# A change to a kernel

A Trainium2 kernel in raw Bass. Each change is traced through the code before it is run; then its result is given, and at the end why.

## The inputs

From the reference program:

~~~python
D_MODEL = 1024
BATCH = 1
SEQ = 256
DEPTH = 2
N_EVEN = (DEPTH + 1) // 2
N_ODD = DEPTH // 2
EPS = 1e-6
GM_GROUPS = 4
GM_CH = D_MODEL // 8
GM_WIDTH = GM_GROUPS * GM_CH
GM_CHUNK = 128
POOL_WINDOWS = (2, 4, 8, 16)
POOL_GROUPS = len(POOL_WINDOWS)
POOL_CH = D_MODEL // 8
POOL_WIDTH = POOL_GROUPS * POOL_CH
POOL_MAXW = max(POOL_WINDOWS)
EVEN_IN = 2 * GM_WIDTH + POOL_WIDTH
EVEN_MIX = GM_WIDTH + POOL_WIDTH
DA_HEADS = D_MODEL // 128
DA_QK_DIM = 64
DA_V_DIM = 2 * DA_QK_DIM
DA_Q_WIDTH = DA_HEADS * 2 * DA_QK_DIM
DA_V_WIDTH = DA_HEADS * DA_V_DIM
ODD_IN = 2 * DA_Q_WIDTH + DA_V_WIDTH
Q_BLOCK = 128
ROPE_THETA = 10000.0
PEER_HEADS = 8
PEER_NKEYS = 128
PEER_EXPERTS = PEER_NKEYS * PEER_NKEYS
PEER_QDIM = 256
PEER_HALF = PEER_QDIM // 2
PEER_TOPK = 16
PEER_TOKEN_BLOCK = 128
DEPTH_2 = 1
N_MEM = 256
D_MIX = D_MODEL
HEAD_DIM = 64
RET_WIDTH = D_MIX // 2
RWKV_WIDTH = D_MIX - RET_WIDTH
RET_HEADS = RET_WIDTH // HEAD_DIM
RWKV_HEADS = RWKV_WIDTH // HEAD_DIM
def setup_inputs(seed=0):
    out = dict(first_inputs(seed))
    for name, value in second_inputs(seed + 1).items():
        if name != "x":
            out[name + "_2"] = value
    return out
def setup_inputs(seed=0):
    import zlib
    import numpy as np
    out = dict(_drawn_inputs(seed))
    spreads = {}
    factors = {'norm_mix': 3.981,
     'norm_ffn': 3.41,
     'ev_g_v': 8.0,
     'ev_b_s': 7.454,
     'ev_pool_scale': 6.049,
     'od_lam_q1': 8.0,
     'od_g_sub': 7.06,
     'ret_gn_w_2': 2.876,
     'ret_gn_b_2': 7.042,
     'rwkv_w_up_2': 8.0,
     'rwkv_a0_2': 3.865,
     'rwkv_a_up_2': 3.745,
     'rwkv_k_k_2': 3.352,
     'rwkv_k_a_2': 2.755,
     'rwkv_gn_w_2': 3.26,
     'rwkv_gn_b_2': 7.379,
     'norm_xattn_2': 8.0,
     'norm_mem_2': 7.089,
     'norm_mlp_2': 5.928}
    for name, (base, spread) in spreads.items():
        noise = np.random.default_rng([zlib.crc32(name.encode()), seed]).standard_normal(out[name].shape)
        drawn = base * np.exp(spread * noise) if base else spread * noise
        out[name] = __import__('jax').numpy.asarray(drawn.astype(out[name].dtype))
    for name, factor in factors.items():
        out[name] = (out[name] * factor).astype(out[name].dtype)
    return out
~~~

## The kernel

This version passes the check below. Parts that the changes do not touch are left out, as marked.

~~~python
import math
import numpy as np
import concourse.bass as bass
from concourse import mybir
F32 = mybir.dt.float32
F32R = mybir.dt.float32r
I32 = mybir.dt.int32
U32 = mybir.dt.uint32
ALU = mybir.AluOpType
ACT = mybir.ActivationFunctionType
AX_X = mybir.AxisListType.X
P = 128
# ... lines 13 to 15 left out
TT = T // P
BANK = 512
RING = 4
HEADS, TOPK, KEYS = 8, 16, 128
# ... lines 20 to 23 left out
LOWEST = -3.0e38
# ... lines 25 to 29 left out
def shape_constants():
# ... lines 31 to 42 left out
    parts = [
        ("ident", eye), ("ones", np.ones((P, P))), ("half_ones", same_half), ("rot", rot),
        ("iota", np.tile(p, (P, 1))), ("iota16", np.tile(np.arange(16), (P, 1))),
# ... lines 46 to 50 left out
    at = 0
# ... lines 52 to 60 left out
    diag = np.where(t <= s, 0.0, LOWEST).astype(np.float32)
# ... lines 62 to 75 left out
    before = (s < t) & chunk_same
# ... lines 77 to 87 left out
        self.sem = nc.alloc_semaphore(name)
# ... lines 89 to 105 left out
class Picks:
    def __init__(self, sb):
        self.top = sb("pick_top", [P, TT, 2, TOPK])
        self.at = sb("pick_at", [P, TT, 2, TOPK], U32)
        self.at_f = sb("pick_at_f", [P, TT, 2, TOPK])
        self.sums = sb("pick_sums", [P, TT, TOPK, TOPK])
        self.best = sb("pick_best", [P, TT, TOPK])
        self.place = sb("pick_place", [P, TT, TOPK], U32)
        self.digit = sb("pick_digit", [P, 2, TT, TOPK], U32)
        self.digit_f = sb("pick_digit_f", [P, 2, TT, TOPK])
        self.chosen = sb("pick_chosen", [P, 2, TT, HEADS * TOPK])
        self.expo = sb("pick_expo", [P, TT, HEADS, TOPK])
        self.total = sb("pick_total", [P, TT * HEADS])
        self.by_pick = sb("by_pick", [P, 3, T])
SCORES_AT = 112 * T
class Core:
    def __init__(self, nc, dram):
# ... lines 123 to 151 left out
        self.pick = Picks(sb)
# ... lines 153 to 160 left out
    def c(self, name):
        a, b = CONST[name]
        return self.const[:, a:b]
# ... lines 164 to 167 left out
        for _ in range(count):
# ... lines 169 to 173 left out
    def load_tile(self, sp, seg, n, slot):
        sp.wait_ge(self.sig("tiles_used").sem, n + (seg.first + 1))
        sp.dma_start(self.raw[:, slot, :], seg.tiles[n]).then_inc(self.sig(f"slot{slot}_loaded").sem, 16)
    def first_tiles(self, sp, k):
        if k < len(self.segments):
            for slot in range(RING):
                self.load_tile(sp, self.segments[k], slot, slot)
    def stream(self, sp, seg, k):
        if seg.count > RING:
            with sp.Fori(1, seg.count // RING) as g:
                for slot in range(RING):
                    self.load_tile(sp, seg, g * RING + slot, slot)
# ... lines 186 to 190 left out
    def make_high(self, act, seg, n, slot):
        act.wait_ge(self.sig(f"slot{slot}_loaded").sem, n * (16 // RING) + 16 * (seg.first // RING + 1))
        self.nc.scalar.activation(self.high[:, slot, :], self.raw[:, slot, :], ACT.Identity) \
            .then_inc(self.sig("high_ready").sem, 1)
    def make_low(self, eng, seg, n, slot):
        eng.wait_ge(self.sig("high_ready").sem, n + (seg.first + slot + 1))
        eng.tensor_tensor(self.low[:, slot, :], self.raw[:, slot, :], self.high[:, slot, :].bitcast(F32), ALU.subtract) \
            .then_inc(self.sig(f"low{slot}_ready").sem, 1)
    def wait_turn(self, pe, seg, turn, slot):
        pe.wait_ge(self.sig(f"low{slot}_ready").sem, turn + (seg.first // RING + 1))
    def first_parts(self, eng, kind):
        seg = self.segments[self.next_segment]
        for slot in range(RING - 1):
            if kind == "high":
                self.make_high(eng, seg, 0, slot)
            elif slot % 2 == (kind == "odd lows"):
                self.make_low(eng, seg, 0, slot)
    def paced(self, eng, seg, per_turn, ahead, make, finish, every=1, prepared=False):
        turns = seg.count // per_turn
        if not prepared:
            for n in range(ahead):
                make(0, n)
        def turn(i, last):
            for t in range(per_turn):
                if (t + 1) % every == 0:
                    finish(i, t)
                if not (last and t + ahead >= per_turn):
                    make(i, t + ahead)
# ... lines 219 to 222 left out
    def norm(self, src, gain, shift, scaled, dst=None):
# ... lines 224 to 227 left out
        sums = self.bank[4][:, 0:T]
# ... lines 229 to 231 left out
        def low(eng, k):
            eng.wait_ge(rounded.sem, rounded.at(k + 1))
            high = self.h_high[:, k, :].bitcast(F32)
            if shift is None:
                eng.tensor_tensor(self.h_low[:, k, :], scaled[:, k, :], high, ALU.subtract)
            else:
                eng.scalar_tensor_tensor(out=self.h_low[:, k, :], in0=scaled[:, k, :], scalar=shift[:, k:k + 1], in1=high,
                                         op0=ALU.add, op1=ALU.subtract)
        with nc.Block() as block:
# ... lines 241 to 260 left out
            def _(pe):
                for k in (0, 1, 5, 6, 7, 2, 3, 4):
# ... lines 263 to 268 left out
                    mm = nc.tensor.matmul(sums, self.c("ones"), scaled[:, k, :], start=(k == 0), stop=(k == 4))
# ... lines 270 to 272 left out
            def _(act):
# ... lines 274 to 277 left out
                nc.scalar.activation(root, sums, ACT.Sqrt, bias=self.c("eps"), scale=1.0 / D).then_inc(rooted.sem, 1)
# ... lines 279 to 285 left out
                def _(pool):
                    self.first_parts(pool, "odd lows")
                    for k in pool_lows:
                        low(pool, k)
# ... lines 290 to 294 left out
    def split(self, src, high, low):
        nc, rounded = self.nc, self.sig("norm_rounded")
        pairs = src.shape[1] // 2
        with nc.Block() as block:
            @block.scalar
            def _(act):
                self.first_parts(act, "high")
                for n in range(pairs):
                    nc.scalar.activation(high[:, 2 * n:2 * n + 2, :], src[:, 2 * n:2 * n + 2, :], ACT.Identity).then_inc(rounded.sem, 1)
            @block.vector
            def _(dve):
                self.first_parts(dve, "even lows")
                for n in range(pairs):
                    dve.wait_ge(rounded.sem, rounded.at(n + 1))
                    nc.vector.tensor_tensor(low[:, 2 * n:2 * n + 2, :], src[:, 2 * n:2 * n + 2, :],
                                            high[:, 2 * n:2 * n + 2, :].bitcast(F32), ALU.subtract)
            @block.gpsimd
            def _(pool):
                self.first_parts(pool, "odd lows")
            @block.tensor
            def _(pe):
                self.keep_warm(3)
        rounded.close(pairs)
    def product(self, out, slot, rhs, k, start, stop):
        high, low = self.high[:, slot, k * P:(k + 1) * P], self.low[:, slot, k * P:(k + 1) * P]
# ... lines 320 to 324 left out
    def linear(self, engine, take, groups=1, rhs=None, loads=()):
# ... lines 326 to 328 left out
        seg, k = self.take_segment()
        blocks = seg.count // groups
        per_turn = RING * groups
        with nc.Block() as block:
            @block.sync
            def _(sp):
                for dst, name in loads:
                    sp.dma_start(dst, self.dram[name]).then_inc(loaded.sem, 16)
                self.stream(sp, seg, k)
                if loads:
                    sp.wait_ge(loaded.sem, loaded.at(16 * len(loads)))
            @block.tensor
            def _(pe):
                with pe.Fori(0, blocks // RING) as turn:
                    for b in range(RING):
                        pe.wait_ge(free.sem, turn * RING + free.at(b + 1 - RING))
                        for g in range(groups):
                            slot = (b * groups + g) % RING
                            pe.wait_ge(sig(f"low{slot}_ready").sem,
                                       turn * groups + ((b * groups + g) // RING + seg.first // RING + 1))
                            for c in range(KB):
                                x = (rhs_high[:, g * KB + c, :], rhs_low[:, g * KB + c, :])
                                mm = self.product(self.bank[b][:, 0:T], slot, x, c, g + c == 0, g == groups - 1 and c == KB - 1)
# ... lines 352 to 360 left out
            def make_low(eng, slots):
                def make(i, t):
                    if t % RING in slots:
                        self.make_low(eng, seg, i * per_turn + (t - t % RING), t % RING)
                return make
            nothing = lambda i, t: None
            @block.scalar
            def _(act):
                self.paced(act, seg, per_turn, RING - 1, make_high(act), take_out(act) if engine == "scalar" else nothing, groups,
                           prepared=True)
            @block.vector
            def _(dve):
                self.paced(dve, seg, per_turn, RING - 1, make_low(dve, (0, 2)), take_out(dve) if engine == "vector" else nothing, groups,
                           prepared=True)
            @block.gpsimd
            def _(pool):
                self.paced(pool, seg, per_turn, RING - 1, make_low(pool, (1, 3)), nothing, prepared=True)
# ... lines 378 to 414 left out
        link(nc.vector.scalar_tensor_tensor(out=core.gain[:, 2 * layer + which, :], in0=scale, scalar=1.0,
                                            in1=core.col(f"{name}{layer}"), op0=ALU.add, op1=ALU.mult))
def setup(core):
# ... lines 418 to 433 left out
    with nc.Block() as block:
        @block.sync
        def _(sp):
            with sp.Fori(0, chunks // 4) as turn:
                for b in range(4):
                    sp.wait_ge(used.sem, turn * 4 + used.at(b + 1))
                    sp.dma_start(buffers[b], tiles[turn * 4 + b]).then_inc(sig(f"chunk{b}_loaded").sem, 16)
            core.first_tiles(sp, 0)
# ... lines 442 to 473 left out
        def _(dve):
# ... lines 475 to 484 left out
            def angles(which, quarter):
# ... lines 486 to 490 left out
                link(nc.vector.tensor_scalar(turns, turns, ROUND, None, ALU.subtract))
# ... lines 492 to 500 left out
            def partial(n):
# ... lines 502 to 505 left out
                link(nc.vector.tensor_tensor(weighed, last, core.silu[:].unsqueeze(2).to_broadcast([P, KB, P]), ALU.mult))
                nc.vector.tensor_reduce(partials[:, n % 2, :], weighed.rearrange("p c n -> p n c"), AX_X, ALU.add) \
# ... lines 508 to 534 left out
    for n, block in enumerate(src):
# ... lines 536 to 538 left out
def token_major(core, jobs):
# ... lines 540 to 542 left out
    for src, dst in jobs:
        blocks = src.shape[1]
        for t in range(TT):
# ... lines 546 to 549 left out
        def _(pe):
            for n, (src, dst, t, b) in enumerate(groups):
                if n >= 4:
                    pe.wait_ge(kept.sem, kept.at(n - 3))
                transposes(core, pe, [src[:, b + i, t * P:(t + 1) * P] for i in range(4)], [core.bank[n % 4]], turned)
        @block.scalar
        def _(act):
            for n, (src, dst, t, b) in enumerate(groups):
                act.wait_ge(turned.sem, turned.at(n + 1))
                nc.scalar.activation(dst[:, t, b * P:(b + 4) * P], core.bank[n % 4][:], ACT.Identity).then_inc(kept.sem, 1)
    turned.close(len(groups))
    kept.close(len(groups))
def even_mixer(core):
# ... lines 563 to 578 left out
    with nc.Block() as block:
        @block.sync
        def _(sp):
            n[0] = core.load(sp, [(spatial, "ev_w_s"), (bias, "ev_b_s"), (inv_count, "inv_count"),
                                    (w_pool, "ev_w_pool"), (mask, "even_mask")])
# ... lines 584 to 596 left out
        def _(act):
            nc.scalar.activation(v, v, ACT.Gelu).then_inc(gelus.sem, 1)
            nc.scalar.activation(u, u, ACT.Gelu)
            act.wait_ge(vars_.sem, vars_.at(1))
            nc.scalar.activation(root, var, ACT.Sqrt, bias=core.c("eps"), scale=1.0 / 512).then_inc(rooted.sem, 1)
        @block.vector
        def _(dve):
            link = Chain(step, dve)
            dve.wait_ge(means.sem, means.at(1))
            link(nc.vector.scalar_tensor_tensor(out=centred, in0=mean.unsqueeze(1).to_broadcast(wide), scalar=-1.0 / 512,
# ... lines 607 to 619 left out
            link(nc.vector.tensor_tensor(pooled, pooled, p, ALU.subtract))
            link(nc.vector.tensor_tensor(spatial, spatial, mask.unsqueeze(1).to_broadcast([P, 4, P]), ALU.mult))
            dve.wait_ge(rooted.sem, rooted.at(1))
            link(nc.vector.reciprocal(root, root))
            link(nc.vector.tensor_tensor(centred, centred, root.unsqueeze(1).to_broadcast(wide), ALU.mult))
# ... lines 625 to 631 left out
    with nc.Block() as block:
        @block.tensor
        def _(pe):
            for t in range(TT):
                for g in range(4):
                    mm = nc.tensor.matmul(core.bank[t][:, g * P:(g + 1) * P], tokens[:, t, g * P:(g + 1) * P],
                                          spatial[:, g, :], start=True, stop=True)
                mm.then_inc(mixed.sem, 1)
            for g in range(4):
                mm = nc.tensor.matmul(core.bank[4 + g][:, 0:T], w_pool[:, g, :], pooled[:, g, :], start=True, stop=True)
                mm.then_inc(pools.sem, 1)
        @block.vector
        def _(dve):
            link = Chain(step, dve)
            for t in range(TT):
# ... lines 647 to 652 left out
            step.used = link.n
        @block.scalar
        def _(act):
            for g in range(4):
                act.wait_ge(pools.sem, pools.at(g + 1))
                nc.scalar.activation(cat[:, 4 + g, :], core.bank[4 + g][:, 0:T], ACT.Identity, scale=core.col("ev_pool_scale", g))
    step.close(step.used)
    mixed.close(TT)
    pools.close(4)
    core.split(cat, core.h_high, core.h_low)
    core.linear("vector", core.add_to_x(lambda n: core.mod[:, 0, bass.ds(n + 2 * KB, 1)]))
def mixer_norm(core, layer):
    core.norm(core.x, core.gain[:, 2 * layer, :], core.mod[:, layer, 0:KB], view(core.arena, 0, 8, T))
def ffn_norm(core, layer):
    core.norm(core.x, core.gain[:, 2 * layer + 1, :], core.mod[:, layer, 3 * KB:4 * KB], view(core.arena, 0, 8, T))
def peer_queries(core, layer):
    nc, sig, A = core.nc, core.sig, core.arena
    queries, keys = view(A, 0, 16, T), view(A, 4096, 16, KEYS)
    core.linear("scalar", core.copy_to(queries), loads=[(A[:, 4096:4096 + 16 * KEYS], f"peer_keys{layer}")])
    scored, kept = sig("keys_scored"), sig("key_scores_kept")
    with nc.Block() as block:
        @block.tensor
        def _(pe):
            for g in range(TT * 4):
                t, first = g // 4, (g % 4) * 4
                if g >= 4:
                    pe.wait_ge(kept.sem, kept.at(g - 3))
                for q in range(4):
                    mm = nc.tensor.matmul(core.bank[g % 4][:, q * KEYS:(q + 1) * KEYS],
                                          queries[:, first + q, t * P:(t + 1) * P], keys[:, first + q, :],
                                          start=True, stop=True)
                mm.then_inc(scored.sem, 1)
        @block.scalar
        def _(act):
            for g in range(TT * 4):
                act.wait_ge(scored.sem, scored.at(g + 1))
                nc.scalar.activation(core.arena[:, SCORES_AT + g * BANK:SCORES_AT + (g + 1) * BANK], core.bank[g % 4][:], ACT.Identity) \
                    .then_inc(kept.sem, 1)
            core.first_parts(act, "high")
        @block.vector
        def _(dve):
            core.first_parts(dve, "even lows")
        @block.gpsimd
        def _(pool):
# ... lines 697 to 702 stand in the diff
    seg, k = core.take_segment()
# ... lines 704 to 710 stand in the diff
        def _(sp):
            core.stream(sp, seg, k)
        @block.tensor
        def _(pe):
            with pe.Fori(0, P // RING) as turn:
                for slot in range(RING):
                    pe.wait_ge(free.sem, turn * RING + free.at(slot + 1 - RING))
                    core.wait_turn(pe, seg, turn, slot)
                    for c in range(KB):
# ... lines 720 to 729 stand in the diff
                core.make_high(act, seg, i * RING + (t - t % RING), t % RING)
            def gelu(i, t):
                act.wait_ge(used.sem, i * RING + (seg.first + RING + t + 1))
                nc.scalar.activation(acts[:, i * RING + t, :], core.bank[t][:, 0:T], ACT.Gelu).then_inc(free.sem, 1)
            with act.Fori(0, safe) as i:
                for t in range(RING):
                    gelu(i, t)
                    high(i, t + RING - 1)
            act.wait_ge(picked.sem, picked.at(1))
            for i in range(safe, P // RING):
                for t in range(RING):
                    gelu(i, t)
                    if i * RING + t + RING - 1 < P:
                        high(i, t + RING - 1)
# ... lines 744 to 801 stand in the diff
    free.close(P)
def peer_gates(core, layer):
    nc, sig, b = core.nc, core.sig, core.pick
    exped, gated, turned, step = sig("gates_exped"), sig("gates_ready"), sig("turned"), sig("dve_step")
    gates = b.expo[:].rearrange("p t h k -> p (t h) k")
    total = b.total[:]
    with nc.Block() as block:
        @block.scalar
        def _(act):
            nc.scalar.activation(b.expo[:], b.expo[:], ACT.Exp).then_inc(exped.sem, 1)
        @block.vector
        def _(dve):
            link = Chain(step, dve)
            dve.wait_ge(exped.sem, exped.at(1))
            link(nc.vector.tensor_reduce(total, gates, AX_X, ALU.add))
            link(nc.vector.reciprocal(total, total))
            nc.vector.tensor_tensor(gates, gates, total.unsqueeze(2).to_broadcast([P, TT * HEADS, TOPK]), ALU.mult) \
                .then_inc(gated.sem, 1)
            step.used = link.n
            for n in range(3):
                dve.wait_ge(turned.sem, turned.at(n + 1))
                nc.vector.tensor_copy(b.by_pick[:, n, :], core.bank[n][:, 0:T])
        @block.tensor
        def _(pe):
            for n in range(3):
                if n == 2:
                    core.keep_warm(3)
                    pe.wait_ge(gated.sem, gated.at(1))
                    src = [b.expo[:, t].rearrange("p h k -> p (h k)") for t in range(TT)]
                else:
                    src = [b.chosen[:, n, t, :] for t in range(TT)]
                transposes(core, pe, src, [core.bank[n]], turned)
    step.close(step.used)
    turned.close(3)
    exped.close(1)
    gated.close(1)
def peer_weigh(core, layer):
    nc, sig, b = core.nc, core.sig, core.pick
    seconds, firsts, spread, taken = (sig(n) for n in ("seconds_ready", "firsts_ready", "gates_spread", "gates_taken"))
    differ, distant, step = sig("differences_ready"), sig("distances_ready"), sig("dve_step")
    acts = view(core.arena, 0, P, T)
    first, second, gate = (b.by_pick[:, n, :] for n in range(3))
    turns, groups = T // 16, 4
    hot_first, hot_second = view(core.scratch, 0, 16, P), view(core.scratch, 2048, 16, P)
    group = lambda hot, g: hot[:, 4 * g:4 * g + 4, :]
    iota = core.c("iota")
# ... lines 848 to 857 left out
    with nc.Block() as block:
        if beside:
            @block.sync
            def _(sp):
                with sp.Fori(0, turns) as turn:
                    for n in range(3):
                        sp.wait_ge(used[n].sem, turn + used[n].at(1))
                        sp.dma_start(blocks[n], core.dram["ada_w1"][turn * 3 + n]).then_inc(sig(f"next_block{n}_loaded").sem, 16)
        @block.gpsimd
        def _(pool):
            with pool.Fori(0, turns) as turn:
                for g in range(groups):
                    pool.wait_ge(spread.sem, turn * groups + spread.at(g + 1))
                    mine = first[:, bass.ds(turn * 16 + 4 * g, 4)].unsqueeze(2).to_broadcast([P, 4, P])
                    nc.gpsimd.tensor_tensor(group(hot_first, g), iota.unsqueeze(1).to_broadcast([P, 4, P]), mine, ALU.subtract) \
                        .then_inc(differ.sem, 1)
# ... lines 874 to 895 left out
        def _(dve):
# ... lines 897 to 900 left out
            def onehots(turn, g):
                dve.wait_ge(spread.sem, turn * groups + spread.at(g + 1))
                for u in range(4):
                    token = turn * 16 + 4 * g + u
                    i = nc.vector.tensor_scalar(group(hot_second, g)[:, u, :], iota, second[:, bass.ds(token, 1)],
                                                gate[:, bass.ds(token, 1)], ALU.is_equal, ALU.mult)
# ... lines 907 to 948 left out
    for s in (seconds, firsts, spread, taken, differ, distant):
        s.close(turns * groups)
def peer_output(core, layer):
    nc, sig = core.nc, core.sig
    used, summed, rounded, split = sig("tiles_used"), sig("experts_summed"), sig("act_rounded"), sig("act_split")
    seg, k = core.take_segment()
    acts = view(core.arena, 0, P, T)
    out = [core.bank[4 + d // 2][:, (d % 2) * T:(d % 2 + 1) * T] for d in range(KB)]
    with nc.Block() as block:
        @block.sync
        def _(sp):
            core.stream(sp, seg, k)
        @block.tensor
        def _(pe):
            for d in range(4):
                nc.tensor.matmul(core.bank[4 + d][:], core.c("zeros"), core.const[:, 0:BANK], start=True, stop=False,
                                 skip_group_check=True)
            with pe.Fori(0, P // RING) as turn:
                for slot in range(RING):
                    core.wait_turn(pe, seg, turn, slot)
                    pe.wait_ge(split.sem, turn * RING + split.at(slot + 1))
                    x = (core.act_high[:, slot, :], core.act_low[:, slot, :])
                    for d in range(KB):
                        mm = core.product(out[d], slot, x, d, False, False)
                    mm.then_inc(used.sem, 1)
            for d in range(4):
                mm = nc.tensor.matmul(core.bank[4 + d][:], core.c("zeros"), core.const[:, 0:BANK], start=False, stop=True,
                                      skip_group_check=True)
            mm.then_inc(summed.sem, 1)
        def high(act):
            def make(i, t):
                core.make_high(act, seg, i * RING + (t - t % RING), t % RING)
                nc.scalar.activation(core.act_high[:, t % RING, :], acts[:, i * RING + t, :], ACT.Identity).then_inc(rounded.sem, 1)
            return make
        @block.scalar
        def _(act):
            def pace(i, t):
                act.wait_ge(used.sem, i * RING + (seg.first + RING + t + 1))
            core.paced(act, seg, RING, RING - 1, high(act), pace)
        @block.vector
        def _(dve):
            def make(i, t):
                dve.wait_ge(rounded.sem, i * RING + rounded.at(t + 1))
# ... lines 992 to 1009 stand in the diff
def peer(core, layer):
    ffn_norm(core, layer)
    peer_queries(core, layer)
    peer_scores(core, layer)
    peer_gates(core, layer)
    peer_weigh(core, layer)
    peer_output(core, layer)
def rope(core, src, dst, pairs, cos, sin):
    nc, sig = core.nc, core.sig
    swapped, taken, straight = sig("halves_swapped"), sig("halves_taken"), sig("straight_ready")
    step = sig("dve_step")
    two = [P, 2, T]
    cosb, sinb = (a.unsqueeze(1).to_broadcast(two) for a in (cos, sin))
    side = core.scratch[:, 0:4 * BANK].rearrange("p (b n t) -> p b n t", b=4, n=2)
    with nc.Block() as block:
        @block.tensor
        def _(pe):
            for n in range(pairs):
                if n >= 4:
                    pe.wait_ge(taken.sem, taken.at(n - 3))
                nc.tensor.matmul(core.bank[n % 4][:], core.c("rot"), src[:, 2 * n:2 * n + 2, :], start=True, stop=True) \
                    .then_inc(swapped.sem, 1)
            core.keep_warm(2)
        @block.gpsimd
        def _(pool):
            for n in range(pairs):
                nc.gpsimd.tensor_tensor(dst[:, 2 * n:2 * n + 2, :], src[:, 2 * n:2 * n + 2, :], cosb, ALU.mult) \
                    .then_inc(straight.sem, 1)
        @block.vector
        def _(dve):
            link = Chain(step, dve)
            for n in range(pairs):
                dve.wait_ge(swapped.sem, swapped.at(n + 1))
                i = nc.vector.tensor_tensor(side[:, n % 4], core.bank[n % 4][:].rearrange("p (n t) -> p n t", n=2), sinb, ALU.mult)
                i.then_inc(taken.sem, 1)
                dve.wait_ge(taken.sem, taken.at(n + 1))
                dve.wait_ge(straight.sem, straight.at(n + 1))
                part = dst[:, 2 * n:2 * n + 2, :]
                nc.vector.tensor_tensor(part, part, side[:, n % 4], ALU.add)
            step.used = link.n
    step.close(step.used)
    for s in (swapped, taken, straight):
        s.close(pairs)
def block_rms(core, src, blocks, ones, count, eps, squares, root, centre=None):
# ... lines 1054 to 1071 left out
        def _(act):
            for n in range(banks):
                act.wait_ge(summed.sem, summed.at(n + 1))
                nc.scalar.activation(root_f[:, n * BANK:(n + 1) * BANK], core.bank[4 + n][:], ACT.Ln, bias=eps,
                                     scale=1.0 / count).then_inc(logged.sem, 1)
            act.wait_ge(logged.sem, logged.at(banks))
            nc.scalar.activation(root_f, root_f, ACT.Exp, scale=-0.5)
# ... lines 1079 to 1096 left out
def odd_mixer(core):
# ... lines 1098 to 1104 left out
    peak, total, minus_lam = A[:, 22144:22152], A[:, 22152:22160], A[:, 22160:22164]
# ... lines 1106 to 1110 left out
    with nc.Block() as block:
        @block.tensor
        def _(pe):
            core.keep_warm(3)
        @block.vector
        def _(dve):
            link = Chain(step, dve)
            for i in range(2):
                link(nc.vector.tensor_tensor(product, lam[:, 2 * i], lam[:, 2 * i + 1], ALU.mult))
                link(nc.vector.tensor_reduce(minus_lam[:, i:i + 1], product, AX_X, ALU.add))
            nc.vector.tensor_scalar(gain, core.col("od_g_sub"), 1.0 - LAM_INIT, None, ALU.mult).then_inc(sig("lam_summed").sem, 1)
            dve.wait_ge(act_step.sem, act_step.at(1))
            link(nc.vector.tensor_tensor(minus_lam[:, 3:4], minus_lam[:, 1:2], minus_lam[:, 0:1], ALU.subtract))
            link(nc.vector.tensor_scalar(minus_lam[:, 3:4], minus_lam[:, 3:4], LAM_INIT, None, ALU.subtract))
            step.used = link.n
        @block.scalar
        def _(act):
            act.wait_ge(sig("lam_summed").sem, sig("lam_summed").at(1))
            nc.scalar.activation(minus_lam[:, 0:2], minus_lam[:, 0:2], ACT.Exp).then_inc(act_step.sem, 1)
# ... lines 1130 to 1136 left out
    sums = lambda h, m, i: of(total, h, m, i)
    minus_peak = lambda h, m, i: of(peak, h, m, i)
    span = (slice(0, P), slice(P, 3 * P))
    with nc.Block() as block:
        @block.tensor
        def _(pe):
            def scores(h):
# ... lines 1144 to 1151 left out
            scores(0)
            scores(1)
            for h in range(HEADS):
                if h + 2 < HEADS:
                    scores(h + 2)
# ... lines 1157 to 1173 left out
        def _(dve):
            link = Chain(step, dve)
            def peaks(h):
# ... lines 1177 to 1186 left out
                nc.vector.tensor_reduce(mine[:, 0:2], s[:, :, 0:P], AX_X, ALU.max)
                link(nc.vector.tensor_reduce(mine[:, 2:4], s[:, :, P:3 * P], AX_X, ALU.max))
                nc.vector.tensor_scalar(mine, mine, -1.0, None, ALU.mult).then_inc(peaked.sem, 1)
            peaks(0)
            for h in range(HEADS):
                if h + 1 < HEADS:
# ... lines 1193 to 1195 left out
                mine = total[:, 4 * (h % 2):4 * (h % 2) + 4]
                link(nc.vector.reciprocal(mine, mine))
                for i in range(2):
                    j = nc.vector.tensor_tensor(sums(h, 1, i), sums(h, 1, i), minus_lam[:, 3:4], ALU.mult)
                link(j)
                for i in range(2):
                    j = nc.vector.tensor_scalar(s[:, 1, span[i]], s[:, 1, span[i]], sums(h, 1, i), None, ALU.mult)
# ... lines 1203 to 1205 left out
                for i in range(2):
                    j = nc.vector.scalar_tensor_tensor(out=combined[:, h % 2, span[i]], in0=s[:, 0, span[i]], scalar=sums(h, 0, i),
# ... lines 1208 to 1211 left out
        def _(act):
            for h in range(HEADS + 1):
                if h < HEADS:
                    act.wait_ge(peaked.sem, peaked.at(h + 1))
                    s = probs[:, h % 2]
                    for m in range(2):
                        for i in range(2):
                            j = nc.scalar.activation(s[:, m, span[i]], s[:, m, span[i]], ACT.Exp, bias=minus_peak(h, m, i),
                                                     accum_out=sums(h, m, i))
# ... lines 1221 to 1224 left out
                if h < HEADS:
# ... lines 1226 to 1229 left out
    for s in (scored, peaked, exped, weighed, flipped, kept, mixed, scored_taken, mixed_taken):
        s.close(HEADS)
# ... lines 1232 to 1234 left out
        def _(dve):
            nc.vector.scalar_tensor_tensor(out=o, in0=o, scalar=gain, in1=root, op0=ALU.mult, op1=ALU.mult)
# ... lines 1237 to 1239 left out
    core.norm(core.x, core.col(gain), None, view(core.arena, 0, 8, T), dst=core.x)
# ... lines 1241 to 1246 left out
def retention(core):
    nc, sig, A = core.nc, core.sig, core.arena
    proj, turned, tokens = view(A, 0, 31, T), view(A, 10496, 8, T), view(A, 12544, 2, 4 * P)
    decay, scores = view(A, 13568, 8, 3 * P), view(A, 16640, 8, 3 * P)
# ... lines 1251 to 1262 left out
    with nc.Block() as block:
        @block.sync
        def _(sp):
            n[0] = core.load(sp, [(A[:, 13568:13568 + 8 * 384], "decay")] + later)
        @block.gpsimd
        def _(pool):
            pool.wait_ge(differ.sem, differ.at(4))
            for b in on_pool:
                i = nc.gpsimd.tensor_scalar(rows(shift, b), rows(shift, b), mu(b), None, ALU.mult)
            i.then_inc(scaled.sem, 1)
            pool.wait_ge(scaled.sem, scaled.at(1))
            for b in on_pool:
                nc.gpsimd.tensor_tensor(rows(p, b), rows(p, b), rows(shift, b), ALU.add)
        @block.tensor
        def _(pe):
# ... lines 1278 to 1284 left out
            for h in range(8):
# ... lines 1286 to 1288 left out
                nc.tensor.matmul(out[:, 0:T], tokens[:, 0, h * 64:(h + 1) * 64], scores[:, h, 0:T], start=True, stop=False,
                                 skip_group_check=True)
                nc.tensor.matmul(out[:, P:T], tokens[:, 1, h * 64:(h + 1) * 64], scores[:, h, T:3 * P], start=False, stop=True,
                                 skip_group_check=True).then_inc(mixed.sem, 1)
        @block.vector
        def _(dve):
            for blocks, channels in ((slice(0, 14), slice(0, P)), (slice(14, 15), slice(0, 32))):
                before, d = p[channels, blocks], shift[channels, blocks]
                nc.vector.tensor_tensor(d[:, :, 1:T], before[:, :, 0:T - 1], before[:, :, 1:T], ALU.subtract).then_inc(differ.sem, 1)
# ... lines 1298 to 1300 left out
            for h in range(8):
# ... lines 1302 to 1304 left out
                nc.vector.tensor_tensor(scores[:, h, :], core.bank[h % 4][:, 0:3 * P], decay[:, h, :], ALU.mult) \
                    .then_inc(decayed.sem, 1)
        @block.scalar
        def _(act):
            for b in range(4):
                act.wait_ge(mixed.sem, mixed.at(2 * b + 2))
                nc.scalar.activation(y[:, b, :], core.bank[4 + b][:, 0:T], ACT.Identity)
# ... lines 1312 to 1321 left out
        def _(pe):
            core.keep_warm(3)
        @block.scalar
        def _(act):
            nc.scalar.activation(squares, proj[:, 12:16], ACT.Silu).then_inc(gated.sem, 1)
        @block.vector
        def _(dve):
            link = Chain(step, dve)
            link(nc.vector.tensor_tensor(centred, centred, root, ALU.mult))
            link(scaled_and_shifted(core, centred, centred, "ret_gn_w_2", "ret_gn_b_2"))
            dve.wait_ge(gated.sem, gated.at(1))
            nc.vector.tensor_tensor(cat[:, 0:4], centred, squares, ALU.mult)
            step.used = link.n
    step.close(step.used)
    gated.close(1)
def rwkv(core):
# ... lines 1338 to 1347 left out
    hidden, sums = sig("hidden_ready"), sig("low_rank_ready")
    with nc.Block() as block:
        @block.scalar
        def _(act):
# ... lines 1352 to 1354 left out
            for b in range(4):
                act.wait_ge(sums.sem, sums.at(b + 1))
# ... lines 1357 to 1360 left out
        def _(pe):
            core.keep_warm(2)
            pe.wait_ge(hidden.sem, hidden.at(1))
            for b in range(4):
# ... lines 1365 to 1368 left out
                nc.tensor.matmul(core.bank[b][:, T:2 * T], g_up_tail[:, c], proj[0:32, 30], start=False, stop=True) \
                    .then_inc(sums.sem, 1)
        @block.vector
        def _(dve):
            for b in range(4):
                nc.vector.tensor_scalar(kk[:, b, :], k[:, b, :], core.col("rwkv_k_k_2", b), None, ALU.mult)
    hidden.close(1)
    sums.close(4)
# ... lines 1377 to 1382 left out
    with nc.Block() as block:
        @block.sync
        def _(sp):
            cols[0] = core.load(sp, [(reset, "reset")])
        @block.vector
        def _(dve):
# ... lines 1389 to 1399 left out
            for b in range(4):
                i = nc.vector.tensor_scalar(squares[:, b, :], a[:, b, :], 1.0, core.col("rwkv_k_a_2", b), ALU.subtract, ALU.mult)
# ... lines 1402 to 1406 left out
        def _(pe):
            pe.wait_ge(squared.sem, squared.at(1))
            for i in range(2):
                mm = nc.tensor.matmul(core.bank[i][:], core.c("half_ones"), flat(squares)[:, i * BANK:(i + 1) * BANK], start=True, stop=True)
            mm.then_inc(summed.sem, 1)
            core.keep_warm(7)
        @block.scalar
        def _(act):
            for i in range(2):
                part = flat(norm)[:, i * BANK:(i + 1) * BANK]
                act.wait_ge(bounded.sem, bounded.at(i + 1))
                nc.scalar.activation(part, part, ACT.Ln).then_inc(logged.sem, 1)
            act.wait_ge(logged.sem, logged.at(2))
            nc.scalar.activation(norm, norm, ACT.Exp, scale=-0.5).then_inc(rooted.sem, 1)
# ... lines 1421 to 1425 left out
    upto, before, inverse, rest = area(7), area(8), area(9), area(10)
# ... lines 1427 to 1430 left out
    with nc.Block() as block:
        @block.tensor
        def _(pe):
            core.keep_warm(12)
        @block.vector
        def _(dve):
            link = Chain(step, dve)
            link(nc.vector.tensor_tensor(before, decay_sum, decay_log, ALU.subtract))
            last = chunks(decay_sum)[:, :, CHUNK - 1:CHUNK].to_broadcast([P, 16, CHUNK])
            nc.vector.tensor_tensor(chunks(rest), last, chunks(decay_sum), ALU.subtract).then_inc(exped.sem, 1)
# ... lines 1441 to 1454 left out
        def _(act):
            act.wait_ge(exped.sem, exped.at(1))
            for dst, src, scale in ((upto, decay_sum, 1.0), (before, before, 1.0), (inverse, decay_sum, -1.0), (rest, rest, 1.0)):
                nc.scalar.activation(dst, src, ACT.Exp, scale=scale).then_inc(exped.sem, 1)
# ... lines 1459 to 1474 left out
    def tile(t):
# ... lines 1476 to 1478 left out
        mask = lambda i: masks[:, i, :].unsqueeze(1).to_broadcast([P, 4, P])
# ... lines 1480 to 1483 left out
            def _(pe):
                for n, (left, right, _, _) in enumerate(kinds):
                    for g in range(2):
                        for h in range(g, 8, 2):
                            mm = nc.tensor.matmul(core.bank[2 * n + g][:, (h // 2) * P:(h // 2 + 1) * P], left[half(h), h // 2, tk],
                                                  right[half(h), h // 2, tk], start=True, stop=True)
                        mm.then_inc(full.sem, 1)
            @block.vector
            def _(dve):
                for n, (_, _, dst, which) in enumerate(kinds):
                    for g in range(2):
                        dve.wait_ge(full.sem, full.at(2 * n + g + 1))
                        nc.vector.tensor_tensor(dst[:, g:8:2, :], bank4(2 * n + g), mask(which), ALU.mult)
            @block.gpsimd
            def _(pool):
                for g in range(8):
                    nc.gpsimd.tensor_copy(inv[:, g, :], core.c("ident"))
                    nc.gpsimd.tensor_copy(inv_T[:, g, :], core.c("ident"))
# ... lines 1502 to 1596 left out
    for t in range(TT):
# ... lines 1598 to 1635 left out
        def _(pe):
            for i in range(2):
                mm = nc.tensor.matmul(core.bank[i][:], core.c("half_ones"), flat(bonus_terms)[:, i * BANK:(i + 1) * BANK],
                                      start=True, stop=True)
            mm.then_inc(full.sem, 1)
            core.keep_warm(5)
# ... lines 1642 to 1662 left out
def cross_attention(core):
# ... lines 1664 to 1677 left out
    with nc.Block() as block:
        @block.tensor
        def _(pe):
            def scores(h):
# ... lines 1682 to 1688 left out
            scores(0)
            for h in range(4):
                if h + 1 < 4:
                    scores(h + 1)
# ... lines 1693 to 1710 left out
        def _(dve):
            link = Chain(step, dve)
            for h in range(4):
                dve.wait_ge(scored.sem, scored.at(h + 1))
                link(nc.vector.tensor_reduce(small[:, 0:2], core.bank[h % 2][:].rearrange("p (i m) -> p i m", i=2), AX_X, ALU.max))
# ... lines 1716 to 1776 left out
        at = COLS_AT[0]
# ... lines 1778 to 1850 left out
        def _(sp):
            sp.dma_start(out, core.x[:]).then_inc(stored.sem, 16)
            sp.wait_ge(stored.sem, 16)
def program(nc, dram, out, steps=STEPS, source=None):
    core = Core(nc, dram)
    for name in SEGMENTS:
        core.add_segment(name)
    for _, step in steps:
# ... lines 1859 to 1877 left out
~~~

## The check

Each version is built for the chip and then run in the instruction-level simulator with its race detector on. The run must end, and the outputs must be finite and agree with the reference within bounds. A version can fail by a data race, a semaphore race, a deadlock, NaN or inf, wrong values, a read of memory that it has not written, or a refusal by the build. The simulator fills memory that was never written with NaN and refuses most reads of bytes that still belong to an earlier tile.

## Change 1, to the kernel above

~~~diff
--- before.py
+++ after.py
@@ -697,6 +697,76 @@
             core.first_parts(pool, "odd lows")
     scored.close(8)
     kept.close(8)
+PICK_STEPS = 16
+PICKED_BY = 104
+def pick_experts(core, link, scores):
+    nc, b = core.nc, core.pick
+    sums = lambda t: b.sums[:, t].rearrange("p a b -> p (a b)")
+    iota = core.c("iota16").unsqueeze(1).to_broadcast([P, 16, 16])
+    for h in range(HEADS):
+        sets = [(t, s, scores[:, t, h, s, :], b.top[:, t, s]) for t in range(TT) for s in range(2)]
+        for t, s, keys, top in sets:
+            i = nc.vector.max(top[:, 0:8], keys)
+        link(i)
+        yield
+        for t, s, keys, top in sets:
+            nc.vector.max_index(b.at[:, t, s, 0:8], top[:, 0:8], keys)
+        yield
+        for t, s, keys, top in sets:
+            i = nc.vector.match_replace(keys, top[:, 0:8], keys, LOWEST)
+        link(i)
+        yield
+        for t, s, keys, top in sets:
+            i = nc.vector.max(top[:, 8:16], keys)
+        link(i)
+        yield
+        for t, s, keys, top in sets:
+            nc.vector.max_index(b.at[:, t, s, 8:16], top[:, 8:16], keys)
+        yield
+        for t in range(TT):
+            i = nc.vector.tensor_tensor(b.sums[:, t], b.top[:, t, 0, :].unsqueeze(2).to_broadcast([P, 16, 16]),
+                                        b.top[:, t, 1, :].unsqueeze(1).to_broadcast([P, 16, 16]), ALU.add)
+        link(i)
+        nc.vector.tensor_copy(b.at_f[:], b.at[:])
+        yield
+        for t in range(TT):
+            i = nc.vector.max(b.best[:, t, 0:8], sums(t))
+        link(i)
+        yield
+        for t in range(TT):
+            nc.vector.max_index(b.place[:, t, 0:8], b.best[:, t, 0:8], sums(t))
+        yield
+        for t in range(TT):
+            i = nc.vector.match_replace(sums(t), b.best[:, t, 0:8], sums(t), LOWEST)
+        link(i)
+        yield
+        for t in range(TT):
+            i = nc.vector.max(b.best[:, t, 8:16], sums(t))
+        link(i)
+        yield
+        for t in range(TT):
+            i = nc.vector.max_index(b.place[:, t, 8:16], b.best[:, t, 8:16], sums(t))
+        nc.vector.tensor_tensor(b.expo[:, :, h, :], b.best[:], b.best[:, :, 0:1].to_broadcast([P, TT, 16]), ALU.subtract)
+        link(i)
+        yield
+        nc.vector.tensor_scalar(b.digit[:, 0], b.place[:], 4, None, ALU.logical_shift_right)
+        link(nc.vector.tensor_scalar(b.digit[:, 1], b.place[:], 15, None, ALU.bitwise_and))
+        link(nc.vector.tensor_copy(b.digit_f[:], b.digit[:]))
+        yield
+        for s in range(2):
+            for t in range(TT):
+                i = nc.vector.tensor_tensor(b.sums[:, t], b.digit_f[:, s, t, :].unsqueeze(2).to_broadcast([P, 16, 16]),
+                                            iota, ALU.is_equal)
+            link(i)
+            yield
+            for t in range(TT):
+                i = nc.vector.tensor_tensor(b.sums[:, t], b.sums[:, t],
+                                            b.at_f[:, t, s, :].unsqueeze(1).to_broadcast([P, 16, 16]), ALU.mult)
+            link(i)
+            for t in range(TT):
+                i = nc.vector.tensor_reduce(b.chosen[:, s, t, h * TOPK:(h + 1) * TOPK], b.sums[:, t], AX_X, ALU.add)
+            link(i)
+            yield
 def peer_scores(core, layer):
     nc, sig = core.nc, core.sig
     used, free, step, picked = sig("tiles_used"), sig("bank_free"), sig("dve_step"), sig("experts_picked")
@@ -704,7 +774,6 @@
     acts = view(core.arena, 0, P, T)
     scores = core.arena[:, SCORES_AT:SCORES_AT + 4096].rearrange("p (t h s n) -> p t h s n", t=TT, h=HEADS, s=2)
     b = core.pick
-    sums = lambda t: b.sums[:, t].rearrange("p a b -> p (a b)")
     safe = SCORES_AT // T // RING
     with nc.Block() as block:
         @block.sync
@@ -720,10 +789,6 @@
                         mm = core.product(core.bank[slot][:, 0:T], slot, (core.h_high[:, c, :], core.h_low[:, c, :]), c,
                                           c == 0, c == KB - 1)
                     mm.then_inc(used.sem, 1)
-        @block.gpsimd
-        def _(pool):
-            core.paced(pool, seg, RING, RING - 1, lambda i, t: core.make_low(pool, seg, i * RING + (t - t % RING), t % RING),
-                       lambda i, t: None, prepared=True)
         @block.scalar
         def _(act):
             def high(i, t):
@@ -744,58 +809,15 @@
         @block.vector
         def _(dve):
             link = Chain(step, dve)
-            for h in range(HEADS):
-                sets = [(t, s, scores[:, t, h, s, :], b.top[:, t, s]) for t in range(TT) for s in range(2)]
-                for t, s, keys, top in sets:
-                    i = nc.vector.max(top[:, 0:8], keys)
-                link(i)
-                for t, s, keys, top in sets:
-                    i = nc.vector.max_index(b.at[:, t, s, 0:8], top[:, 0:8], keys)
-                for t, s, keys, top in sets:
-                    i = nc.vector.match_replace(keys, top[:, 0:8], keys, LOWEST)
-                link(i)
-                for t, s, keys, top in sets:
-                    i = nc.vector.max(top[:, 8:16], keys)
-                link(i)
-                for t, s, keys, top in sets:
-                    i = nc.vector.max_index(b.at[:, t, s, 8:16], top[:, 8:16], keys)
-                for t in range(TT):
-                    i = nc.vector.tensor_tensor(b.sums[:, t], b.top[:, t, 0, :].unsqueeze(2).to_broadcast([P, 16, 16]),
-                                                b.top[:, t, 1, :].unsqueeze(1).to_broadcast([P, 16, 16]), ALU.add)
-                link(i)
-                nc.vector.tensor_copy(b.at_f[:], b.at[:])
-                for t in range(TT):
-                    i = nc.vector.max(b.best[:, t, 0:8], sums(t))
-                link(i)
-                for t in range(TT):
-                    nc.vector.max_index(b.place[:, t, 0:8], b.best[:, t, 0:8], sums(t))
-                for t in range(TT):
-                    i = nc.vector.match_replace(sums(t), b.best[:, t, 0:8], sums(t), LOWEST)
-                link(i)
-                for t in range(TT):
-                    i = nc.vector.max(b.best[:, t, 8:16], sums(t))
-                link(i)
-                for t in range(TT):
-                    i = nc.vector.max_index(b.place[:, t, 8:16], b.best[:, t, 8:16], sums(t))
-                nc.vector.tensor_tensor(b.expo[:, :, h, :], b.best[:], b.best[:, :, 0:1].to_broadcast([P, TT, 16]), ALU.subtract)
-                link(i)
-                nc.vector.tensor_scalar(b.digit[:, 0], b.place[:], 4, None, ALU.logical_shift_right)
-                link(nc.vector.tensor_scalar(b.digit[:, 1], b.place[:], 15, None, ALU.bitwise_and))
-                link(nc.vector.tensor_copy(b.digit_f[:], b.digit[:]))
-                iota = core.c("iota16").unsqueeze(1).to_broadcast([P, 16, 16])
-                for s in range(2):
-                    for t in range(TT):
-                        i = nc.vector.tensor_tensor(b.sums[:, t], b.digit_f[:, s, t, :].unsqueeze(2).to_broadcast([P, 16, 16]),
-                                                    iota, ALU.is_equal)
-                    link(i)
-                    for t in range(TT):
-                        i = nc.vector.tensor_tensor(b.sums[:, t], b.sums[:, t],
-                                                    b.at_f[:, t, s, :].unsqueeze(1).to_broadcast([P, 16, 16]), ALU.mult)
-                    link(i)
-                    for t in range(TT):
-                        i = nc.vector.tensor_reduce(b.chosen[:, s, t, h * TOPK:(h + 1) * TOPK], b.sums[:, t], AX_X, ALU.add)
-                    link(i)
-            nc.vector.tensor_copy(b.total[:, 0:1], b.best[:, 0, 0:1]).then_inc(picked.sem, 1)
+            picking = pick_experts(core, link, scores)
+            done = 0
+            for n in range(RING - 1, P):
+                core.make_low(dve, seg, n - n % RING, n % RING)
+                while done < HEADS * PICK_STEPS and done * PICKED_BY < n * HEADS * PICK_STEPS:
+                    next(picking)
+                    done += 1
+                    if done == HEADS * PICK_STEPS:
+                        nc.vector.tensor_copy(b.total[:, 0:1], b.best[:, 0, 0:1]).then_inc(picked.sem, 1)
             step.used = link.n
     step.close(step.used)
     picked.close(1)
@@ -992,18 +1014,11 @@
                 slot = t % RING
                 nc.vector.tensor_tensor(core.act_low[:, slot, :], acts[:, i * RING + t, :], core.act_high[:, slot, :].bitcast(F32),
                                         ALU.subtract).then_inc(split.sem, 1)
-                if slot % 2 == 0:
-                    core.make_low(dve, seg, i * RING + (t - slot), slot)
+                core.make_low(dve, seg, i * RING + (t - slot), slot)
             core.paced(dve, seg, RING, RING - 1, make, lambda i, t: None)
             dve.wait_ge(summed.sem, summed.at(1))
             for d in range(KB):
                 core.add_to_x(lambda n: core.mod[:, layer, 5 * KB + n:5 * KB + n + 1])(d, out[d])
-        @block.gpsimd
-        def _(pool):
-            def make(i, t):
-                if t % 2:
-                    core.make_low(pool, seg, i * RING + (t - t % RING), t % RING)
-            core.paced(pool, seg, RING, RING - 1, make, lambda i, t: None)
     summed.close(1)
     rounded.close(P)
     split.close(P)
~~~

### Trace

**Step 1. The diff in order.**
- Hunk 1 adds `PICK_STEPS = 16`, `PICKED_BY = 104` and the generator `pick_experts`. It touches `pick_top`, `pick_at`, `pick_at_f`, `pick_sums`, `pick_best`, `pick_place`, both digit buffers, `pick_chosen`, `pick_expo`, the scores in the arena and `dve_step`.
- Hunk 2 drops the local lambda `sums`.
- Hunk 3 removes the gpsimd body of `peer_scores`, which made lows for tiles 3..127 (`low`, `high_ready`, `low{slot}_ready`).
- Hunk 4 replaces the vector body: one low per tile, generator steps between lows, and the `picked` increment inside the loop.
- Hunk 5, in `peer_output`, gives all four low slots to VectorE and removes the gpsimd body.

**Step 2. Does the generator have 16 yields per head?** In order: max, max_index, match_replace, max, max_index, sums plus `at_f`, best max, place, match_replace, best max, place plus `expo`, digits. That is 12. The `s` loop yields twice for each of two values, giving 4. The total is 16 per head and 128 in all. The 128th `next` stops at the last yield, after the last `link(i)` of h=7, so no `StopIteration` is raised and no work is left behind it.

**Step 3. When do the steps run?** The condition is `done * 104 < n * 128`.
- n=3: bound 384; done goes 0, 1, 2, 3 and stops at 4 (416).
- n=4: bound 512; done 4 (416) passes and done 5 (520) stops.
- n=52: bound 6656; stops at 64.
- n=103: bound 13184; 126*104=13104 passes, so done becomes 127.
- n=104: bound 13312; 127*104=13208 passes, done becomes 128, and the `picked` copy is emitted once.
- n=105..127: lows only.

`picked.close(1)` matches one increment.

**Step 4. Are the same lows made?** The removed body ran `paced` with ahead 3 and `prepared=True`: `make(i, t+3)` covers tiles 3..127. The new loop is `range(RING - 1, P)`, also 3..127. Tiles 0..2 come from `first_parts` in `peer_queries`: VectorE slots 0 and 2, GpSimd slot 1. For n=5, `make_low(dve, seg, 4, 1)` waits for `high_ready` at 4+first+1+1 = first+6, the sixth high, which is tile 5. For n=127 it waits for 124+first+4 = first+128. Each slot gets 32 increments: slot 0 from tiles 0,4,...,124 and slot 3 from 3,...,127. `wait_turn` asks turn+first//4+1, at most 32 above the base. The counts agree.

**Step 5. Does one engine now carry a cycle?** VectorE must reach n=104 before `picked`. ScalarE makes highs in the safe loop, `safe` = 112*T//T//4 = 28; its last high is 27*4+3+3 = tile 114, all before `act.wait_ge(picked.sem, ...)`. High 104 follows `gelu` of tile 101, which needs TensorE to finish tile 101, which needs low 101, already issued on VectorE ahead of low 104. The picking steps wait only on their own chain. After low 104 the remaining steps run and `picked` rises. The safe loop then needs tile 111 used, hence lows 105..111, whose highs are at most 114 and do not depend on `picked`. Later highs 115..127 come after the wait, which is then met. Had the last step landed beyond tile 114, a cycle would exist; 104 is below that.

**Step 6. Can `acts` overwrite scores still in use?** Acts row 112 starts at 112*T, exactly `SCORES_AT`. Rows 112..127 are written only in `range(safe, P // RING)`, behind the `picked` wait. The increment sits on a copy issued after every read of the keys, with many linked instructions between the last `max_index` on them and this copy. Rows below 112 do not reach the scores.

**Step 7. Is a low slot free when rewritten?** Low n needs high n. High n is issued after `gelu` of tile n-3 waited on `tiles_used`, which covers tile n-4, the previous occupant of the slot. Example: low 7 (slot 3) needs high 7, after `used` of tile 4, hence tile 3 is consumed. Raw slot reuse waits on `tiles_used`, and TensorE consumed the tile only after `low{slot}_ready`. Both the write-after-read and the raw read are chained.

**Step 8. Did cutting the chain at yields expose a same-engine read?** The Trainium skill states that a Vector read after a Vector write needs a semaphore. Compare the reads:
- `max_index` and `match_replace` read `top[0:8]` after `link(i)` on the maxes.
- The sums read `top[8:16]` after a link.
- `at_f` reads `at` after the link on the sums, issued behind both index writes.
- Digits read `place[8:16]` after `link(i)` on `max_index`; `place[0:8]` is older.
- `expo` reads `best` after the link on the second best max.
- `digit_f` reads both digits after the link on the second.
- The mult reads `sums` after the link on `is_equal`, and the reduce after the link on the mult.
- The final copy reads `best` long after a link.

Instruction order and links are those of the old body; `make_low` between them touches only `low`, `raw` and `high`. The body of `Chain` is left out. Each link still attaches to the last instruction of its set, and no link is dropped. Per head there are 16 links, and `step.used = link.n` is read after the loop.

**Step 9. Is `low1_ready` raced by two engines?** GpSimd increments it in `peer_queries`, VectorE in the `peer_scores` block. TensorE's count for turn 1 is reached only with VectorE's increment, after GpSimd's. The earlier code crossed engines likewise at slots 0 and 2, and the order across blocks holds for both. No block now has two engines incrementing one slot's semaphore.

**Step 10. `peer_output`.** The VectorE `make(i, t)` waits for `rounded` of tile i*4+t, writes `act_low`, then makes the low with slot = t%4. For t=5, i=0: n=4, slot 1, waits first+6. ScalarE issues `make_high` before the activation that raises `rounded`, so the second wait adds no cycle. The prologue makes 0, 1, 2 and the turns make 3..127; odd slots receive 32 each, as GpSimd gave them. The high of tile n again follows use of tile n-3, so neither `low` nor `act_low` is overwritten early. The removed waits on `high_ready` recur inside the unconditional `make_low`.

**Step 11. Legality and names.** `eng.tensor_tensor` on VectorE with these SBUF operands is the form used in `linear` and `first_parts`. `iota`, `sums`, `nc` and `b` are defined in the generator; `link` and `scores` are passed. No shown use of the removed lambda remains in `peer_scores`. Blocks without a gpsimd body occur in `token_major`. No allocation grows.

**Step 12. Weighing.** The riskiest new arrangement is VectorE holding both the lows and the picking that ScalarE waits for. It is closed by `PICKED_BY = 104` against highs through tile 114 made before `act.wait_ge(picked.sem, picked.at(1))`. Counts, slots and links all agree. The forecast is that the version passes; what remains uncertain lies in the omitted helper lines.

Verdict before the run: it passes the check (chance of passing: 93 in 100).

### Result

The version passed the check. It also gave the right result on a Trainium2 chip.

## Why change 1 passed

A near version deadlocked:

~~~text
DeadlockException: Deadlock detected!
simulate(): machine quiescent with 52 timeline(s) still parked — deadlock:
  core 0 I-12865: parked on SemWait { wait: SyncWait { sync_type: semaphore, id: 114, ant_name: Some("tiles_used"), wait_mode: sem_ge_reg, wait_value: None, wait_reg: Some("SP_tmp_2004") }, receive_overhead_ns: 0 }
  core 0 I-2123: parked on SemWait { wait: SyncWait { sync_type: semaphore, id: 140, ant_name: Some("low3_ready"), wait_mode: sem_ge_reg, wait_value: None, wait_reg: Some("PE_tmp_2036") }, receive_overhead_ns: 29 }
~~~

From that version to this one:

~~~diff
--- before.py
+++ after.py
@@ -817,5 +817,6 @@
                     next(picking)
                     done += 1
-            nc.vector.tensor_copy(b.total[:, 0:1], b.best[:, 0, 0:1]).then_inc(picked.sem, 1)
+                    if done == HEADS * PICK_STEPS:
+                        nc.vector.tensor_copy(b.total[:, 0:1], b.best[:, 0, 0:1]).then_inc(picked.sem, 1)
             step.used = link.n
     step.close(step.used)
~~~

In `peer_scores` VectorE now makes the low of every tile from 3 on, while ScalarE stops at `act.wait_ge(picked.sem, picked.at(1))` between its high for tile 114 and its high for tile 115. So `picked` must rise at a point VectorE can reach using highs up to 114.

With `PICKED_BY = 104` the 128th picking step runs at n=104. The test `if done == HEADS * PICK_STEPS:` inside the loop puts the copy with `.then_inc(picked.sem, 1)` there. Low 104 needs only high 104, so the increment precedes any low that depends on the wait.

The near version finished the 128 steps at the same n but issued the copy after `for n in range(RING - 1, P)`. VectorE then had to issue low 115 first. Its `high_ready` wait needs high 115, which ScalarE issues only after `picked`: a cycle.

The message fits. TensorE is parked on `low3_ready`, and 115 % 4 = 3. The queue with `SP_tmp_2004` is parked on `tiles_used`, likely for a later tile. The printed lines of the message do not show the VectorE and ScalarE waits. The rule comes from the code, and the message confirms a deadlock.

The trace in hindsight. The forecast was right. Step 5 decided it: last high before the wait is 27*4+3+3 = 114, last picking step at n=104, and a cycle if the signal came beyond 114. Step 3 supplied the position: 127*104 = 13208 is below 104*128 = 13312, so done reaches 128 there. Recounted: 16 yields and 16 links per head, and 32 low increments per slot. Step 8 rested in part on the omitted body of `Chain`. The result settles that doubt for the simulator, and the chip run gave the right result.

To carry over. When work that one engine waits for is interleaved with a stream that the waiting engine also feeds, find the last item fed before the wait and check that the signal is issued before the stream needs the next one; placing the signal after the loop can close a cycle even if the work ended earlier.
